# A change to a kernel

A Trainium2 kernel in raw Bass. Each change is traced through the code before it is run; then its result is given, and at the end why.

## The inputs

From the reference program:

~~~python
D_MODEL = 1024
BATCH = 1
SEQ = 256
DEPTH = 2
CTX_LEN = 256
GRID_W = 64
HEAD_DIM = 64
N_HEADS = 8
N_KV_HEADS = 2
GQA = N_HEADS // N_KV_HEADS
ATTN_WIDTH = N_HEADS * HEAD_DIM
KV_WIDTH = N_KV_HEADS * HEAD_DIM
WINDOW = 128
ATTN_BLOCK = 128
ATTN_SCALE = HEAD_DIM ** -0.5
ROPE_BASE = 10000.0
CONV_WIDTH = D_MODEL // 4
GM_WIDTH = D_MODEL // 4
GM_GROUPS = 4
GM_HEAD = GM_WIDTH // GM_GROUPS
CHUNK = 128
MIX_WIDTH = ATTN_WIDTH + CONV_WIDTH + GM_WIDTH
IN_WIDTH = ATTN_WIDTH + 2 * KV_WIDTH + 3 * CONV_WIDTH + 2 * GM_WIDTH
SPLIT_POINTS = (ATTN_WIDTH,
                ATTN_WIDTH + KV_WIDTH,
                ATTN_WIDTH + 2 * KV_WIDTH,
                ATTN_WIDTH + 2 * KV_WIDTH + CONV_WIDTH,
                ATTN_WIDTH + 2 * KV_WIDTH + 2 * CONV_WIDTH,
                ATTN_WIDTH + 2 * KV_WIDTH + 3 * CONV_WIDTH,
                ATTN_WIDTH + 2 * KV_WIDTH + 3 * CONV_WIDTH + GM_WIDTH)
N_GROUPS = 4
EXP_PER_GROUP = 8
TOP_K = 2
MOE_BLOCK = 128
def setup_inputs(seed=0):
    out = dict(first_inputs(seed))
    for name, value in second_inputs(seed + 1).items():
        if name != "x":
            out[name + "_2"] = value
    return out
def setup_inputs(seed=0):
    import zlib
    import numpy as np
    out = dict(_drawn_inputs(seed))
    spreads = {}
    factors = {'attn_sink': 8.0,
     'gm_bs': 5.396,
     'b_rg': 6.98,
     'b_re': 3.906,
     'swa_sinks_2': 8.0,
     'ssm_norm_w_2': 3.565,
     'norm_xq_w_2': 8.0,
     'norm_mem_w_2': 8.0}
    for name, (base, spread) in spreads.items():
        noise = np.random.default_rng([zlib.crc32(name.encode()), seed]).standard_normal(out[name].shape)
        drawn = base * np.exp(spread * noise) if base else spread * noise
        out[name] = __import__('jax').numpy.asarray(drawn.astype(out[name].dtype))
    for name, factor in factors.items():
        out[name] = (out[name] * factor).astype(out[name].dtype)
    return out
~~~

## The kernel

This version passes the check below. Parts that the changes do not touch are left out, as marked.

~~~python
from collections import defaultdict
from contextlib import ExitStack
import numpy as np
import concourse.bass as bass
from concourse import mybir
F32 = mybir.dt.float32
I32 = mybir.dt.int32
ALU = mybir.AluOpType
ACT = mybir.ActivationFunctionType
AX = mybir.AxisListType.X
P = 128
D = 1024
DC = D // P
DEPTH = 2
NX = 2
NH, HD, NKV = 8, 64, 2
GQA = NH // NKV
E = 32
NG, EPG = 4, 8
ALPHA = (2 * DEPTH) ** 0.25
# ... lines 21 to 28 left out
XS_W = SLOT_BLOCKS[0] * P + P
NO_ROW = 4096
# ... lines 31 to 37 stand in the diff
_C = {}
_o = 0
# ... lines 40 to 74 left out
        inv = np.float32(1.0) / (np.float32(10000.0) ** (np.arange(0, 64, 2, dtype=np.float32) / np.float32(64)))
# ... lines 76 to 83 left out
def program(nc, d, ctx):
    def sb(name, shape, dt=F32):
        return ctx.enter_context(nc.sbuf_tensor(name, shape, dt))
    def sem(name):
        return ctx.enter_context(nc.semaphore(name))
    cst = sb("cst", [P, CONST_W])
    ring = sb("ring", [P, RING, DC, 512])
    S = sb("S", [P, 4, D])
    hb = sb("hb", [P, 4, D])
    hT = sb("hT", [P, 4 * D])
    modB = sb("modB", [P, 4, D])
    lnB = sb("lnB", [P, 2, D])
    small = sb("small", [P, 1024])
# ... lines 97 to 104 left out
    SCR = 14900
    scr = sb("scr", [P, SCR])
# ... lines 107 to 123 left out
            return v
    hT8 = hT[:, :].rearrange("p (c t) -> p c t", c=DC)
# ... lines 126 to 133 stand in the diff
    ropet = cv(512)
    vA = cv(4, 128)
# ... lines 136 to 143 left out
    cv = Carve()
# ... lines 145 to 153 left out
    cv = Carve()
# ... lines 155 to 166 left out
    cv = Carve(3072)
# ... lines 168 to 181 left out
    cv = Carve(5120)
# ... lines 183 to 188 left out
    cv = Carve(8192)
    yg = [cv(2, D), cv(2, D)]
    cv = Carve(attn_end)
    ropeu = cv(512)
    vaB = cv(2, 128)
    vbB = cv(2, 512)
    qaT = cv(4, 256)
    kaT = cv(2, 256)
# ... lines 197 to 202 left out
    cv = Carve(attn_end)
    qmT = cv(8, 256)
# ... lines 205 to 211 stand in the diff
    gaB = modB[:, 2, :].rearrange("p (t x) -> p t x", t=2)
    gbB = modB[:, 3, :].rearrange("p (t x) -> p t x", t=2)
    mixB = hb[:, :, :].rearrange("p a b -> p (a b)").rearrange("p (t x) -> p t x", t=2)
    hB = S[:, 2:4, :]
    memV = hb[:, 0:2, :].rearrange("p a (c t) -> p (a c) t", c=4)
    values = hb[:, 2:4, :].rearrange("p a b -> p (a b)")
# ... lines 218 to 225 left out
    rB = lnB[:, 1, 256:512]
# ... lines 227 to 235 left out
    nm = col(32).rearrange("p (t h) -> p t h", t=4)
    rsum = col(32).rearrange("p (t h) -> p t h", t=4)
    rinv = col(32).rearrange("p (t h) -> p t h", t=4)
    mx = col(2)
    snk = col(8)
    esk = col(8)
# ... lines 242 to 255 left out
    cs = col(80)
    eacs = col(16)
# ... lines 258 to 267 left out
    nrm = col(8).rearrange("p (k t) -> p k t", k=4)
# ... lines 269 to 276 left out
    av_full, av_free = sem("av_full"), sem("av_free")
# ... lines 278 to 282 left out
    tp_full, tp_free = sem("tp_full"), sem("tp_free")
    sc_full, sc_free = sem("sc_full"), sem("sc_free")
# ... lines 285 to 298 left out
    c_exp, c_ready = sem("c_exp"), sem("c_ready")
# ... lines 300 to 306 stand in the diff
    w_ready = sem("w_ready")
# ... lines 308 to 333 left out
    def scb(n):
        return ps[:, 6 + n % 2, :]
# ... lines 336 to 383 left out
    def _(pe):
        T = defaultdict(int)
        mm = nc.tensor.matmul
# ... lines 387 to 391 left out
        def av_bank():
            if T["av"] >= 1:
                pe.wait_ge(av_free, T["av"])
            T["av"] += 1
            return av_bank_
        def tp_bank():
            if T["tp"] >= 2:
                pe.wait_ge(tp_free, T["tp"] - 1)
            T["tp"] += 1
            return tpb(T["tp"] - 1)
        def sc_bank():
            if T["sc"] >= 2:
                pe.wait_ge(sc_free, T["sc"] - 1)
            T["sc"] += 1
            return scb(T["sc"] - 1)
        def tile(g):
            pe.wait_ge(ring_full[g % RING], 16 * (g // RING + 1))
            return ring[:, g % RING, :, :]
        def release(g):
            released[g] = (acc_full, T["acc"])
        def need(name, s, n=1):
            T[name] += n
            pe.wait_ge(s, T[name])
        def turn(chunks):
            bank = tp_bank()
            for i, c in enumerate(chunks):
                last = nc.tensor.transpose(bank[:, i * P:(i + 1) * P], c, ident)
            last.then_inc(tp_full, 1)
# ... lines 420 to 422 left out
        def rows_times(lhs, w, cols, n=DC):
            bank = acc_bank()
# ... lines 425 to 465 stand in the diff
                o = HD * (h % 2)
                mm(bank[:, 0:hi(n) - lo(n)], qT[o:o + HD, h // 2, n * P:(n + 1) * P],
                   kT[o:o + HD, h // GQA, lo(n):hi(n)], start=True, stop=True).then_inc(sc_full, 1)
            return score
        for l in range(DEPTH):
# ... lines 471 to 501 left out
            def of_rows(g, t, off, cols):
                w = tile(g)
                rows_times(lambda c: hT8[:, c, t * P:(t + 1) * P], lambda c: w[:, c, off:off + cols], cols)
# ... lines 505 to 585 left out
            def fill(i):
                if l == 0:
                    if i < 17 and i % 3 < 2:
                        product(i // 3, i % 3)
                    elif i < 17:
                        ada(own_at[4 + i // 3])
                    elif i in (19, 21, 23):
                        ada(own_at[9 + (i - 19) // 2])
                    elif i in (20, 22, 24, 26):
                        if i == 20:
                            need("v", v_ready)
                        gate_rows((i - 20) // 2)
                    elif i in (25, 27, 29, 31):
                        ada(next_at + (i - 25) // 2)
                else:
                    if i in (0, 1, 3, 5, 7, 9):
                        product((i + 1) // 2)
                    elif i < 10:
                        ada(own_at[3 + i // 2])
                    elif i < 14:
                        ada(own_at[i - 2])
                    elif i == 14:
# ... lines 608 to 620 stand in the diff
            pe.wait_ge(tp_free, T["tp"])
            if l == 0:
                turn_mod_columns()
            mk_at = g + 2
# ... lines 625 to 631 stand in the diff
            def memory_keys(n):
                for at in range(T["keys"], T["keys"] + n):
# ... lines 634 to 640 left out
                    if q == 1 and c == DC - 1:
                        last.then_inc(sc_full, 1)
                        released[mk_at + k // 2] = (sc_full, T["sc"])
                T["keys"] += n
            def route(t, between=0):
# ... lines 646 to 648 left out
                pe.wait_ge(tp_free, T["tp"])
# ... lines 650 to 850 left out
        for l in range(DEPTH):
# ... lines 852 to 878 left out
            def fill(i):
                stream(T["half"] // 2, T["half"] % 2)
                T["half"] += 1
            pe.wait_ge(tp_free, T["tp"])
# ... lines 883 to 885 left out
            pe.wait_ge(tp_free, T["tp"])
# ... lines 887 to 897 left out
            def running_sums():
# ... lines 899 to 904 left out
                mm(bank[:, 72:80], const("ones"), spf[:, 0, 0:8], start=True, stop=False)
                mm(bank[:, 72:80], const("uincl"), spf[:, 1, 0:8], start=False, stop=True).then_inc(acc_full, 1)
# ... lines 907 to 913 stand in the diff
            for t in range(NX):
                need("qk", qk_ready)
# ... lines 916 to 932 stand in the diff
                for c in (0, 4):
                    turn([xc[:, c + i, t * P:(t + 1) * P] for i in range(4)])
# ... lines 935 to 943 left out
            def out_product(t, n, k, lhs):
                w = tile(out_at + 2 * k + n)
                bank = acc_bank()
                for c in range(DC):
                    last = mm(bank, lhs(c), w[:, c, :], start=(c == 0), stop=(c == DC - 1))
# ... lines 949 to 955 stand in the diff
                bank = acc_bank()
                for h in range(8 * q, 8 * q + 8):
                    o = (h % 8) * HD
                    last = mm(bank[:, o:o + HD], decays[4 * t + h // 4][:, h % 4 * P:(h % 4 + 1) * P],
                              xdt[:, t, h * HD:(h + 1) * HD], start=True, stop=True)
                last.then_inc(acc_full, 1)
# ... lines 962 to 973 stand in the diff
            need("v", v_ready)
# ... lines 975 to 994 left out
            pe.wait_ge(tp_free, T["tp"] - 2)
            out_ssm(0, 0)
            out_ssm(0, 1)
            pe.wait_ge(tp_free, T["tp"])
# ... lines 999 to 1011 left out
            pe.wait_ge(tp_free, T["tp"])
# ... lines 1013 to 1015 left out
            pe.wait_ge(tp_free, T["tp"])
            memory_queries(1, 0)
            memory_queries(1, 1)
            kmT, vm = memory_tile(g + 2)
            def mem_score(n, h):
# ... lines 1021 to 1024 left out
                last.then_inc(sc_full, 1)
            def turn_attended(t):
                need("h", h_ready)
                for c in (0, 4):
# ... lines 1029 to 1037 stand in the diff
            turn_attended(1)
            rows(g + 4, 0, 512)
            pe.wait_ge(tp_free, T["tp"])
# ... lines 1041 to 1045 left out
    def _(sp_):
# ... lines 1047 to 1056 left out
        for l in range(DEPTH):
# ... lines 1058 to 1061 left out
            if l == 0:
                dense(lambda i: tiles[i], 4, baseA[l])
                sp_.dma_start(ident, d["consts"][:, 0:P]).then_inc(ident_in, 16)
                sp_.dma_start(S[:, 0:2, :], d["x"].rearrange("(t p) n -> p t n", p=P)).then_inc(x_in, 16)
                dense(lambda i: tiles[4 + i], 1, baseA[l] + 4)
                sp_.dma_start(S[:, 2:4, :], d["ctx"].rearrange("(t p) n -> p t n", p=P)).then_inc(ctx_in, 16)
                sp_.dma_start(cst[:, P:], d["consts"][:, P:]).then_inc(const_in, 16)
                dense(lambda i: tiles[5 + i], 1, baseA[l] + 5)
                sp_.dma_start(lnB[:, :, :], d["mem_2"].rearrange("(t p) n -> p t n", p=P)).then_inc(mem_rows, 16)
# ... lines 1071 to 1123 left out
        T = defaultdict(int)
# ... lines 1125 to 1255 left out
    def _(act):
        T = defaultdict(int)
        A = nc.scalar.activation
        def copy_turned(out, n, scale=None):
            T["tp"] += 1
            act.wait_ge(tp_full, T["tp"])
            src = tpb(T["tp"] - 1)[:, 0:n * P].rearrange("p (c x) -> p c x", c=n)
            A(out, src, ACT.Copy, scale=1.0 if scale is None else scale).then_inc(tp_free, 1)
        def for_dve(f):
# ... lines 1265 to 1286 stand in the diff
            for i in range(4):
                last = A(hT16[:, out + c + i, t * P:(t + 1) * P], tpb(T["tp"] - 1)[:, i * P:(i + 1) * P], ACT.Copy,
                         scale=wcol[:, k, l, c + i:c + i + 1])
            last.then_inc(tp_free, 1)
        def turned_stream(l, t):
            for c in (0, 4):
                T["tp"] += 1
                act.wait_ge(tp_full, T["tp"])
                for i in range(4):
                    last = A(hT8[:, c + i, t * P:(t + 1) * P], tpb(T["tp"] - 1)[:, i * P:(i + 1) * P], ACT.Identity,
                             bias=modc[:, l, 0, t // 2, c + i:c + i + 1],
                             scale=modc[:, l, 1, t // 2, c + i:c + i + 1])
                last.then_inc(tp_free, 1)
        def root_of_row(t):
            for_dve(lambda: A(rstd[:, t:t + 1], rstd[:, t:t + 1], ACT.Sqrt))
        for l in range(DEPTH):
            nt = 4 if l < DEPTH - 1 else NX
            if l == 0:
                act.wait_ge(c_in, 16)
                A(ce, cact[:, :, :], ACT.Exp, scale=-1.0).then_inc(c_exp, 1)
# ... lines 1307 to 1312 left out
            if l == 0:
# ... lines 1314 to 1316 left out
                last.then_inc(act_to_dve, 1)
# ... lines 1318 to 1324 left out
                act.wait_ge(tp_free, T["tp"])
                for k in range(DEPTH):
                    act.dma_start(memT_d[k], modB[:, 2 * k:2 * k + 2, :].rearrange("p a b -> p (a b)")).then_inc(mem_out, 16)
            for t in range(4):
                if t < nt:
                    copy_turned(qTA[:, :, t * P:(t + 1) * P], 4, QSCALE)
                copy_turned(kTA[:, :, t * P:(t + 1) * P], 2)
# ... lines 1332 to 1343 stand in the diff
                T["tp"] += 1
            def memory_out(dst, bank):
                act.wait_ge(sc_full, T["sc"] + 1)
                A(dst, bank, ACT.Copy).then_inc(sc_free, 1)
# ... lines 1348 to 1362 left out
            act.wait_ge(sc_free, T["sc"])
            act.dma_start(kv_d[l][:, 0:2048], keys_new).then_inc(kv_out, 16)
            B0, K0 = blocks_before[l], slot_blocks_before[l]
            def take_block(k):
# ... lines 1367 to 1369 left out
                A(xs_hi[:, 0, c], bank[:, 384:512], ACT.Copy).then_inc(xs_act, 1)
# ... lines 1371 to 1373 left out
            def expert_tokens(p, index, done):
                at = act.value_load(starts[0:1, index], min_val=0, max_val=SLOT_BLOCKS[l] * P)
                A(xgT[:, p, 0:3, :], xs_lo[:, :, bass.ds(at, P)], ACT.Copy)
                A(xgT[:, p, 3:8, :], xs_hi[:, :, bass.ds(at, P)], ACT.Copy).then_inc(done, 1)
# ... lines 1378 to 1437 left out
            act.wait_ge(sc_free, T["sc"])
            act.dma_start(kv_d[l][:, 2048:4096], values).then_inc(kv_out, 16)
# ... lines 1440 to 1443 left out
        def softplus_exps(i):
# ... lines 1445 to 1449 left out
        def weighted_stream(t, k, n, l):
            for c in (0, 4) if (k, l, t) != (0, 0, 0) else ():
                weighted(0, c, t, k, l)
            A(squares, S[:, t, :], ACT.Square, accum_out=nrm[:, n, t:t + 1]).then_inc(act_to_dve, 1)
            root(n, t)
        def sums_to_memory(l):
            T["tp"] += 1
            act.wait_ge(tp_full, T["tp"])
            A(sum_rows, tpb(T["tp"] - 1)[0:80, 0:P], ACT.Copy).then_inc(tp_free, 1)
            act.wait_ge(tp_free, T["tp"])
            act.dma_start(sums_d[l], sum_rows).then_inc(sums_out, 16)
        def decay_exps(i):
# ... lines 1462 to 1468 left out
        def attended_turned(t):
            for c in (0, 4):
                copy_turned(hT16[:, c:c + 4, t * P:(t + 1) * P], 4)
        for l in range(DEPTH):
            for t in range(NX):
                weighted_stream(t, 0, 0, l)
# ... lines 1475 to 1483 stand in the diff
                for c in (0, 4):
# ... lines 1485 to 1493 stand in the diff
            for c in (0, 4):
# ... lines 1495 to 1497 left out
                weighted(8, c, 1, 2, l)
# ... lines 1499 to 1506 stand in the diff
            root(3, t)
    @block.vector
    def _(dve):
        T = defaultdict(int)
        V = nc.vector
        def step(ins):
            T["dve"] += 1
            ins.then_inc(dve_step, 1)
            dve.wait_ge(dve_step, T["dve"])
        def go(ins):
            T["dve"] += 1
            ins.then_inc(dve_step, 1)
        def done():
            dve.wait_ge(dve_step, T["dve"])
        def tell(ins, s):
            T[s.name] += 1
            ins.then_inc(s, 1)
            dve.wait_ge(s, T[s.name])
        def tt(out, a, b, op):
            return V.tensor_tensor(out, a, b, op)
        def ts(out, a, s1, s2, op0, op1=None):
            if op1 is None:
                return V.tensor_scalar(out, a, s1, None, op0)
            return V.tensor_scalar(out, a, s1, s2, op0, op1)
        def stt(out, a, s, b, op0, op1):
            return V.scalar_tensor_tensor(out=out, in0=a, scalar=s, in1=b, op0=op0, op1=op1)
# ... lines 1533 to 1536 left out
        def read(ins):
            tell(ins, acc_free)
        def by_act(ins=None):
            if ins is None:
                ins = V.tensor_copy(mx[:, 1:2], mx[:, 0:1])
            ins.then_inc(dve_to_act, 1)
            T["a2d"] += 1
            dve.wait_ge(act_to_dve, T["a2d"])
        def rope(out, bank, heads, table, t, halves):
# ... lines 1546 to 1560 left out
            return tt(out, out, ropet[:, 0:heads * HD].rearrange("p (h x) -> p h x", h=heads), ALU.add)
        def av_job():
# ... lines 1563 to 1594 stand in the diff
                    s2 = s.rearrange("p (k l) -> p k l", l=P)
                    step(tt(s2, s2, ck(h, nk // P), ALU.add))
                elif nk <= 256:
                    tell(tt(s, bank[:, 0:nk], m, ALU.add), sc_free)
# ... lines 1599 to 1619 stand in the diff
                k = c // 512
# ... lines 1621 to 1635 left out
        def ask(ins):
            ins.then_inc(dve_to_act, 1)
            T["a2d"] += 1
        def answer():
            dve.wait_ge(act_to_dve, T["a2d"])
# ... lines 1641 to 1671 left out
        for l in range(DEPTH):
# ... lines 1673 to 1677 left out
            def mod_columns(k, n):
                dve.wait_ge(tp_full, n)
                T["tp_free"] = n - 1
                src = tpb(n - 1).rearrange("p (m x) -> p x m", x=32)
                step(V.tensor_copy(modc[:, k, 0, :, :], src[:, 0:2, 0:DC]))
                tell(ts(modc[:, k, 1, :, :], src[:, 0:2, DC:2 * DC], 1.0, None, ALU.add), tp_free)
                if k == 1:
                    g2, b2 = (ln2c[:, i, :].unsqueeze(1).to_broadcast([P, 2, DC]) for i in range(2))
                    tmp = ce.rearrange("p c r -> p r c")
                    step(tt(tmp, modc[:, k, 1, :, :], b2, ALU.mult))
                    step(tt(modc[:, k, 0, :, :], modc[:, k, 0, :, :], tmp, ALU.add))
                    step(tt(modc[:, k, 1, :, :], modc[:, k, 1, :, :], g2, ALU.mult))
                tell(V.tensor_copy(mx[:, 1:2], mx[:, 0:1]), modc_ready)
# ... lines 1691 to 1833 left out
            def beside_last(i):
# ... lines 1835 to 1840 left out
                if 12 <= i:
# ... lines 1842 to 1852 stand in the diff
                    convolve(i - 12, 0)
                if i == 3:
# ... lines 1855 to 1867 stand in the diff
                for t in range(nt):
                    take_gates(t)
            tell(V.tensor_copy(mx[:, 1:2], mx[:, 0:1]), v_ready)
# ... lines 1871 to 1877 stand in the diff
            def into_norm(r):
# ... lines 1879 to 1885 stand in the diff
            dve.wait_ge(gate_in, loads(l, 1))
            for t in range(nt):
# ... lines 1888 to 1895 stand in the diff
                r = 2 * (t // 2)
                step(tt(hb[:, t, :], S[:, t, :], modB[:, r + 1, :], ALU.mult))
# ... lines 1898 to 2131 left out
        for l in range(DEPTH):
            r1 = nrm[:, 0, :]
# ... lines 2134 to 2140 left out
            def take(k):
                bank, what, part = acc_job(), STREAM[k // 2], k % 2
                pair = bank.rearrange("p (a b) -> p a b", a=2)
                r2 = rB.unsqueeze(1).to_broadcast([P, 2, 256])
                if what[0] == "x":
                    m = 2 * int(what[1]) + part
                    read(tt(xp[:, 2 * m:2 * m + 2, 3:259], pair, r2, ALU.mult))
                elif what == "qb":
# ... lines 2149 to 2160 stand in the diff
                    if k == 3:
                        go(ts(y, xp[:, c, 3:259], cwB[:, c, 3:4], cbB[:, c:c + 1], ALU.mult, ALU.add))
# ... lines 2163 to 2165 left out
            v, e_, z_, o_ = sp
            def softplus(i):
                if i == 1:
                    for t in range(NX):
# ... lines 2170 to 2185 stand in the diff
                    step(tt(o_, o_, z_, ALU.mult))
                    step(ts(v, v, 0.0, None, ALU.max))
# ... lines 2188 to 2192 left out
            def beside_a(i):
# ... lines 2194 to 2209 left out
            def beside_b(i):
# ... lines 2211 to 2231 left out
                tell(rope(mixB[:, t, 0:512].rearrange("p (h x) -> p h x", h=NH), bank, NH, rtab, t, 1), qk_ready)
            bank = acc_job()
# ... lines 2234 to 2254 stand in the diff
                w3 = decays[i].rearrange("p (h l) -> p h l", h=4)
# ... lines 2256 to 2339 left out
            def put_m(n, hq, bank, inv):
                out = mixB[:, n, hq * 512:(hq + 1) * 512].rearrange("p (h x) -> p h x", h=2)
# ... lines 2342 to 2349 stand in the diff
                if l + 1 < DEPTH:
# ... lines 2351 to 2415 left out
~~~

## The check

Each version is built for the chip and then run in the instruction-level simulator with its race detector on. The run must end, and the outputs must be finite and agree with the reference within bounds. A version can fail by a data race, a semaphore race, a deadlock, NaN or inf, wrong values, a read of memory that it has not written, or a refusal by the build. The simulator fills memory that was never written with NaN and refuses most reads of bytes that still belong to an earlier tile.

## Change 1, to the kernel above

~~~diff
--- before.py
+++ after.py
@@ -31,7 +31,7 @@
 ADA_TILES = 12
 IN2_TILES, OUT2_TILES, MEM_TILES = 12, 4, 5
 STREAM = ("x0", "qb", "kb", "vb", "x1", "x2", "ga", "gb", "z0", "z1")
-TURNED = ("x0", "x1", "x2", "qb", "kb")
+TURNED = ("x0", "x1", "x2", "qb", "kb", "ga", "gb")
 MEM_K, MEM_V = (16, 17), (18, 19)
 GATE_ROWS, SHIFT_ROWS, LAST_ROWS = slice(4, 6), slice(6, 10), slice(10, 12)
 ORDER_B = (1, 0, 9, 3, 4, 5, 10, 11, 2, 6, 7, 8, 12, 14, 13, 15, 20, 21, 22, 23)
@@ -126,8 +126,8 @@
     hT16 = hT[:, :].rearrange("p (c t) -> p c t", c=16)
     xs_lo = hT[:, 0:3 * XS_W].rearrange("p (c t) -> p c t", c=3)
     cv = Carve()
-    sbuf_s = cv(2, 512)
-    sbuf_p = cv(2, 512)
+    sbuf_s = cv(2, 516)
+    sbuf_p = cv(2, 516)
     sbuf_pT = cv(2, 4, 128)
     attn_end = cv.at
     cv = Carve(attn_end)
@@ -205,7 +205,7 @@
     xpf = xp.rearrange("p a b -> p (a b)")
     xdt = xpf[:, 0:2048].rearrange("p (a b) -> p a b", a=2)
     xds = xpf[:, 2048:3072]
-    mixT = scr[:, 0:2048].rearrange("p (c t) -> p c t", c=DC)
+    residual_rows = sbuf_pT.rearrange("p a b c -> p (a b c)")
     cbm = sbuf_pT.rearrange("p a b c -> p (a b c)")[:, 0:512].rearrange("p (t g l) -> p t g l", t=2, g=2)
     stT = qaT.rearrange("p a b -> p (a b)").rearrange("p (g x) -> p g x", g=2)
     zB = modB[:, 0:2, :]
@@ -300,7 +300,7 @@
     h_ready = sem("h_ready")
     qk_ready = sem("qk_ready")
     nm_ready = sem("nm_ready")
-    p_ready = sem("p_ready")
+    p_ready, p_scaled = sem("p_ready"), sem("p_scaled")
     dve_to_act = sem("dve_to_act")
     act_to_dve = sem("act_to_dve")
     v_ready = sem("v_ready")
@@ -425,41 +425,51 @@
             for c in range(n):
                 last = mm(bank[:, 0:cols], lhs(c), w(c), start=(c == 0), stop=(c == n - 1))
             last.then_inc(acc_full, 1)
-        def attention(units, score, values, nkc, hw, fill=None, step=2):
-            per = 512 // hw
-            for i in range(min(2, len(units))):
+        def turn_weights(i, nkc):
+            turn([sbuf_p[:, i % 2, k * P:(k + 1) * P] for k in range(nkc)])
+        def paired_attention(units, score, values, nkc, fill):
+            T["p"] += len(units)
+            for i in range(2):
                 score(*units[i])
-            T["bank"] = None
-            def turn_weights(i):
+            fill(0)
+            for i in range(0, len(units), 2):
+                n, h = units[i]
+                for k in (i, i + 1):
+                    need("scaled", p_scaled)
+                    turn_weights(k, nkc(n))
+                    turned = T["tp"]
+                    if k == i:
+                        for at in range(i + 2, min(i + 4, len(units))):
+                            score(*units[at])
+                    if k > 0:
+                        fill(k)
+                if h == 0:
+                    T["bank"] = av_bank()
+                pe.wait_ge(tp_free, turned)
+                for b in range(nkc(n)):
+                    for q in range(2):
+                        last = mm(T["bank"][HD * q:HD * q + HD, h // 2 * P:(h // 2 + 1) * P], values(n, h + q, b),
+                                  sbuf_pT[:, q, b, :], start=(b == 0), stop=(b == nkc(n) - 1))
+                if h == NH - 2:
+                    last.then_inc(av_full, 1)
+        def memory_attention(units, score, values, beside):
+            for i in range(2):
+                score(*units[i])
+            for i, (n, h) in enumerate(units):
                 need("p", p_ready)
-                turn([sbuf_p[:, i % 2, k * P:(k + 1) * P] for k in range(nkc(units[i][0]))])
-            def weigh(i):
-                n, h = units[i]
-                if h % per == 0:
+                turn_weights(i, 2)
+                turned = T["tp"]
+                if i + 2 < len(units):
+                    score(*units[i + 2])
+                beside(i)
+                pe.wait_ge(tp_free, turned)
+                if h % 2 == 0:
                     T["bank"] = av_bank()
-                o = (h % per) * hw
-                for k in range(nkc(n)):
-                    last = mm(T["bank"][:, o:o + hw], sbuf_pT[:, i % 2, k, :], values(n, h, k),
-                              start=(k == 0), stop=(k == nkc(n) - 1))
-                if h % per == per - 1:
+                for k in range(2):
+                    last = mm(T["bank"][:, h % 2 * 256:(h % 2 + 1) * 256], sbuf_pT[:, i % 2, k, :], values(h, k),
+                              start=(k == 0), stop=(k == 1))
+                if h % 2 == 1:
                     last.then_inc(av_full, 1)
-            if fill:
-                fill(0)
-            for i in range(0, len(units), step):
-                group = range(i, i + step)
-                turned = []
-                for k in group:
-                    turn_weights(k)
-                    turned.append(T["tp"])
-                    if k == i:
-                        for at in group:
-                            if at + 2 < len(units):
-                                score(*units[at + 2])
-                    if fill and k > 0:
-                        fill(k)
-                for k in group:
-                    pe.wait_ge(tp_free, turned[k - i])
-                    weigh(k)
         def gqa_score(qT, kT, lo, hi):
             def score(n, h):
                 bank = sc_bank()
@@ -608,13 +618,11 @@
                         need("v", v_ready)
                         for t in range(nt):
                             gate_rows(t)
-            attention([(n, h) for n in range(nt) for h in range(NH)],
+            paired_attention([(n, h) for n in range(nt) for h in range(NH)],
                       gqa_score(qTA, kTA, lambda n: 0 if n < NX else 256, lambda n: 512),
                       lambda n, h, k: vA[:, k + (0 if n < NX else 2), (h // GQA) * HD:(h // GQA + 1) * HD],
-                      lambda n: 4 if n < NX else 2, HD, fill)
-            for t in range(nt):
-                need("h", h_ready)
-                turn([hb[:, t, i * P:(i + 1) * P] for i in range(4)])
+                      lambda n: 4 if n < NX else 2, fill)
+            need("h", h_ready, nt)
             need("v", v_ready)
             for t in range(nt):
                 turn([hb[:, t, (6 + i) * P:(7 + i) * P] for i in range(2)])
@@ -625,7 +633,9 @@
             g = mk_at + 2
             def mixed(t):
                 for j in range(2):
-                    of_rows(mk_at - 2 + j, t, 0, 512)
+                    w = tile(mk_at - 2 + j)
+                    rows_times(lambda c: hb[:, t, c * P:(c + 1) * P] if c < 4 else hT8[:, c, t * P:(t + 1) * P],
+                               lambda c: w[:, c, :], 512)
                     if t == nt - 1:
                         release(mk_at - 2 + j)
             T["keys"] = 0
@@ -907,7 +917,7 @@
             def fill_and_sums(i):
                 if i == 8:
                     running_sums()
-                if i == 12:
+                if i == 13:
                     pe.wait_ge(sums_ready, l + 1)
                     nc.tensor.transpose(tp_bank()[0:80, 0:P], cs, ident).then_inc(tp_full, 1)
                 fill(i)
@@ -916,17 +926,18 @@
                 turn([mixB[:, t, i * P:(i + 1) * P] for i in range(4)])
                 turn([mixB[:, t, 512 + i * P:512 + (i + 1) * P] for i in range(2)])
             pe.wait_ge(tp_free, T["tp"])
-            attention([(n, h) for n in range(NX) for h in range(NH)],
-                      gqa_score(qaT, kaT, lambda n: 0, lambda n: (n + 1) * P),
-                      lambda n, h, k: vaB[:, k, (h // GQA) * HD:(h // GQA + 1) * HD], lambda n: n + 1, HD, fill_and_sums)
+            paired_attention([(n, h) for n in range(NX) for h in range(NH)],
+                             gqa_score(qaT, kaT, lambda n: 0, lambda n: (n + 1) * P),
+                             lambda n, h, k: vaB[:, k, (h // GQA) * HD:(h // GQA + 1) * HD], lambda n: n + 1,
+                             fill_and_sums)
             def fox_score(n, h):
                 bank = sc_bank()
                 o = HD * (h % 2)
                 w = (n + 1) * P
                 mm(bank[:, 0:w], qbT[o:o + HD, h // 2, n * P:(n + 1) * P], kbT[o:o + HD, h // 2, 0:w],
                    start=True, stop=True).then_inc(sc_full, 1)
-            attention([(n, h) for n in range(NX) for h in range(NH)], fox_score,
-                      lambda n, h, k: vbB[:, k, h * HD:(h + 1) * HD], lambda n: n + 1, HD, fill)
+            paired_attention([(n, h) for n in range(NX) for h in range(NH)], fox_score,
+                             lambda n, h, k: vbB[:, k, h * HD:(h + 1) * HD], lambda n: n + 1, fill)
             stream(17)
             need("v", v_ready)
             for t in range(NX):
@@ -949,7 +960,7 @@
                 last.then_inc(acc_full, 1)
                 release(out_at + 2 * k + n)
             def out_attended(t, n):
-                out_product(t, n, 0, lambda c: mixT[:, c, t * P:(t + 1) * P])
+                out_product(t, n, 0, lambda c: mixB[:, t, c * P:(c + 1) * P])
             def out_ssm(t, n):
                 out_product(t, n, 1, lambda c: hT16[:, 8 + c, t * P:(t + 1) * P])
             def inside(t, q):
@@ -962,12 +973,10 @@
             def carried(q):
                 bank = acc_bank()
                 mm(bank, xc[:, 10 + q, P:2 * P], stT[:, q, :], start=True, stop=True).then_inc(acc_full, 1)
-            for t in range(NX):
-                need("h", h_ready)
-                for c in (0, 4):
-                    turn([mixB[:, t, (c + i) * P:(c + i + 1) * P] for i in range(4)])
+            need("h", h_ready)
+            out_attended(0, 0)
+            need("h", h_ready)
             pe.wait_ge(tp_free, T["tp"])
-            out_attended(0, 0)
             need("w", w_ready)
             inside(0, 0)
             inside(0, 1)
@@ -1029,9 +1038,9 @@
                     turn([mixB[:, t, (c + i) * P:(c + i + 1) * P] for i in range(4)])
             need("v", v_ready)
             tile(g + 2)
-            attention([(n, h) for n in range(NX) for h in range(4)], mem_score,
-                      lambda n, h, k: vm[:, k, h * 256:(h + 1) * 256], lambda n: 2, 256,
-                      lambda i: turn_attended(0) if i == 6 else None, step=1)
+            memory_attention([(n, h) for n in range(NX) for h in range(4)], mem_score,
+                             lambda h, k: vm[:, k, h * 256:(h + 1) * 256],
+                             lambda i: turn_attended(0) if i == 6 else None)
             released[g + 2] = (av_full, T["av"])
             pe.wait_ge(tp_free, T["tp"])
             rows(g + 3, 0, 512)
@@ -1265,22 +1274,29 @@
             T["d2a"] += 1
             act.wait_ge(dve_to_act, T["d2a"])
             f().then_inc(act_to_dve, 1)
-        def attention(units, nkc, sink, heads, serve=None, after=None):
+        def weights(i, n, h, nk):
+            T["nm"] += 1
+            act.wait_ge(nm_ready, T["nm"])
+            A(sbuf_p[:, i % 2, 0:nk], sbuf_s[:, i % 2, 0:nk], ACT.Exp, bias=nm[:, n, h:h + 1],
+              accum_out=rsum[:, n, h:h + 1]).then_inc(p_ready, 1)
+        def paired_attention(units, nkc, sink, serve, after=None):
+            for i in range(0, len(units), 2):
+                for k in (i, i + 1):
+                    n, h = units[k]
+                    weights(k, n, h, P * nkc(n) + sink)
+                for k in (i, i + 1):
+                    copy_turned(sbuf_pT[:, k % 2, 0:nkc(units[k][0]), :], nkc(units[k][0]))
+                    if after:
+                        after(k)
+                if i > 0:
+                    serve(i - 1)
+                serve(i)
+            serve(len(units) - 1)
+        def memory_attention(units, after):
             for i, (n, h) in enumerate(units):
-                T["nm"] += 1
-                act.wait_ge(nm_ready, T["nm"])
-                nk = P * nkc(n)
-                A(sbuf_p[:, i % 2, 0:nk], sbuf_s[:, i % 2, 0:nk], ACT.Exp, bias=nm[:, n, h:h + 1],
-                  accum_out=rsum[:, n, h:h + 1]).then_inc(p_ready, 1)
-                if sink and i >= heads and (i - 2) % heads == 0:
-                    for_dve(lambda: A(esk, esk, ACT.Exp))
-                if serve:
-                    serve(i)
-                copy_turned(sbuf_pT[:, i % 2, 0:nkc(n), :], nkc(n))
-                if after:
-                    after(i)
-            if sink:
-                for_dve(lambda: A(esk, esk, ACT.Exp))
+                weights(i, n, h, 256)
+                copy_turned(sbuf_pT[:, i % 2, 0:2, :], 2)
+                after(i)
         def weighted(out, c, t, k, l):
             T["tp"] += 1
             act.wait_ge(tp_full, T["tp"])
@@ -1332,12 +1348,10 @@
             def gelu_and_sqrt(i):
                 if i == 2 - l:
                     for_dve(lambda: A(guv[:, 0:nt, :], guv[:, 0:nt, :], ACT.Gelu_apprx_tanh))
-                if i == (6 if l == 0 else 2):
+                if i == (6 if l == 0 else 3):
                     for_dve(lambda: A(rstd[:, 0:nt], rstd[:, 0:nt], ACT.Sqrt))
-            attention([(n, h) for n in range(nt) for h in range(NH)], lambda n: 4 if n < NX else 2, True, NH,
-                      gelu_and_sqrt)
-            for t in range(nt):
-                copy_turned(hT8[:, 0:4, t * P:(t + 1) * P], 4)
+            paired_attention([(n, h) for n in range(nt) for h in range(NH)], lambda n: 4 if n < NX else 2, 1,
+                             gelu_and_sqrt)
             for t in range(nt):
                 copy_turned(hT8[:, 6:8, t * P:(t + 1) * P], 2)
             if l == 0:
@@ -1475,9 +1489,9 @@
             for t in range(NX):
                 copy_turned(qaT[:, :, t * P:(t + 1) * P], 4, QSCALE)
                 copy_turned(kaT[:, :, t * P:(t + 1) * P], 2)
-            attention([(n, h) for n in range(NX) for h in range(NH)], lambda n: n + 1, True, NH, softplus_exps,
-                      lambda i: sums_to_memory(l) if i == 12 else None)
-            attention([(n, h) for n in range(NX) for h in range(NH)], lambda n: n + 1, False, NH, decay_exps)
+            paired_attention([(n, h) for n in range(NX) for h in range(NH)], lambda n: n + 1, 1, softplus_exps,
+                             lambda i: sums_to_memory(l) if i == 13 else None)
+            paired_attention([(n, h) for n in range(NX) for h in range(NH)], lambda n: n + 1, 0, decay_exps)
             silu(xc[:, :, :])
             silu(modB[:, 2:4, :])
             for t in range(NX):
@@ -1485,9 +1499,6 @@
                     copy_turned(xsn[:, t, c * P:(c + 4) * P].rearrange("p (c x) -> p c x", c=4), 4)
             copy_turned(bmn.rearrange("p (c x) -> p c x", c=2), 2)
             A(esk, esk, ACT.Copy).then_inc(act_to_dve, 1)
-            for t in range(NX):
-                for c in (0, 4):
-                    copy_turned(mixT[:, c:c + 4, t * P:(t + 1) * P], 4)
             silu(zB[:, 0, :])
             square_of_ssm(0)
             silu(zB[:, 1, :])
@@ -1499,8 +1510,8 @@
             for_dve(lambda: A(nrm[:, 1, :], nrm[:, 1, :], ACT.Sqrt))
             for t in range(NX):
                 weighted_stream(t, 1, 2, l)
-            attention([(n, h) for n in range(NX) for h in range(4)], lambda n: 2, False, 4,
-                      after=lambda i: attended_turned(0) if i == 6 else None)
+            memory_attention([(n, h) for n in range(NX) for h in range(4)],
+                             lambda i: attended_turned(0) if i == 6 else None)
             attended_turned(1)
         for t in range(NX):
             for_dve(lambda: A(squares, S[:, t, :], ACT.Square, accum_out=nrm[:, 3, t:t + 1]))
@@ -1563,32 +1574,26 @@
             T["av"] += 1
             dve.wait_ge(av_full, T["av"])
             return av_bank_
-        def attention(units, keys, masks, cq, sink, heads, hw, finish, extra=None, scale=None, ck=None):
-            per = 512 // hw
-            lag = min(3, per // 2)
-            def close(i):
-                n, hq = units[i][0], units[i][1] // per
-                hs = slice(hq * per, (hq + 1) * per)
-                dve.wait_ge(p_ready, T["p"] + i + 1)
-                if sink:
-                    step(tt(esk, snk, nm[:, n, hs], ALU.add))
-                    by_act()
-                    step(tt(rsum[:, n, hs], rsum[:, n, hs], esk, ALU.add))
-                step(V.reciprocal(rinv[:, n, hs], rsum[:, n, hs]))
-                bank = av_job().rearrange("p (h x) -> p h x", h=per)
-                finish(n, hq, bank, rinv[:, n, hs].unsqueeze(2).to_broadcast([P, per, hw]))
-            for i, (n, h) in enumerate(units):
-                T["sc"] += 1
-                dve.wait_ge(sc_full, T["sc"])
-                bank = scb(T["sc"] - 1)
-                if i >= 2:
-                    dve.wait_ge(p_ready, T["p"] + i - 1)
+        def score_bank():
+            T["sc"] += 1
+            dve.wait_ge(sc_full, T["sc"])
+            return scb(T["sc"] - 1)
+        def least(n, h, s, sink):
+            step(V.tensor_reduce(mx[:, 0:1], s, AX, ALU.max))
+            if sink:
+                tell(ts(nm[:, n, h:h + 1], mx[:, 0:1], snk[:, h:h + 1], -1.0, ALU.max, ALU.mult), nm_ready)
+            else:
+                tell(ts(nm[:, n, h:h + 1], mx[:, 0:1], -1.0, None, ALU.mult), nm_ready)
+        def paired_attention(units, keys, masks, cq, sink, finish, extra, ck=None):
+            def scores(i):
+                n, h = units[i]
+                bank = score_bank()
                 nk = keys(n)
                 s = sbuf_s[:, i % 2, 0:nk]
-                m = masks(n) if masks else None
-                if scale:
-                    tell(ts(s, bank[:, 0:nk], scale(n), None, ALU.mult), sc_free)
-                elif m is None:
+                m = masks(n)
+                if sink:
+                    go(V.tensor_copy(sbuf_s[:, i % 2, nk:nk + 1], snk[:, h:h + 1]))
+                if m is None:
                     tell(V.tensor_copy(s, bank[:, 0:nk]), sc_free)
                 elif cq is not None:
                     tell(stt(s, bank[:, 0:nk], cq(n, h), m, ALU.subtract, ALU.add), sc_free)
@@ -1599,21 +1604,45 @@
                 else:
                     step(tt(s[:, 0:256], bank[:, 0:256], m, ALU.add))
                     tell(V.tensor_copy(s[:, 256:nk], bank[:, 256:nk]), sc_free)
-                step(V.tensor_reduce(mx[:, 0:1], s, AX, ALU.max))
-                if sink:
-                    tell(ts(nm[:, n, h:h + 1], mx[:, 0:1], snk[:, h:h + 1], -1.0, ALU.max, ALU.mult), nm_ready)
-                else:
-                    tell(ts(nm[:, n, h:h + 1], mx[:, 0:1], -1.0, None, ALU.mult), nm_ready)
-                if i >= per and (i - lag) % per == per - 1:
-                    close(i - lag)
-                if extra and i % 2 == 0:
-                    for at in range(max(i - 1, 0), i + 1):
-                        extra(at)
-            if extra:
-                extra(len(units) - 1)
-            for i in range(len(units) - lag, len(units)):
-                if i % per == per - 1:
-                    close(i)
+                done()
+                least(n, h, s, sink)
+            def scaled(i):
+                n, h = units[i]
+                p = sbuf_p[:, i % 2, 0:keys(n)]
+                dve.wait_ge(p_ready, T["p"] + i + 1)
+                step(V.reciprocal(rinv[:, n, h:h + 1], rsum[:, n, h:h + 1]))
+                tell(ts(p, p, rinv[:, n, h:h + 1], None, ALU.mult), p_scaled)
+            for i in range(0, len(units), 2):
+                for k in (i, i + 1):
+                    scores(k)
+                for k in (i, i + 1):
+                    scaled(k)
+                if i > 0:
+                    extra(i - 1)
+                extra(i)
+                if i > 0 and units[i][1] == 0:
+                    finish(units[i][0] - 1, av_job())
+            extra(len(units) - 1)
+            finish(units[-1][0], av_job())
+            T["p"] += len(units)
+        def memory_attention(units, scale, finish):
+            def close(i):
+                n, h = units[i]
+                hs = slice(h - 1, h + 1)
+                dve.wait_ge(p_ready, T["p"] + i + 1)
+                step(V.reciprocal(rinv[:, n, hs], rsum[:, n, hs]))
+                finish(n, h // 2, av_job().rearrange("p (h x) -> p h x", h=2),
+                       rinv[:, n, hs].unsqueeze(2).to_broadcast([P, 2, 256]))
+            for i, (n, h) in enumerate(units):
+                bank = score_bank()
+                if i >= 2:
+                    dve.wait_ge(p_ready, T["p"] + i - 1)
+                s = sbuf_s[:, i % 2, 0:256]
+                tell(ts(s, bank[:, 0:256], scale(n), None, ALU.mult), sc_free)
+                least(n, h, s, False)
+                if i >= 2 and i % 2 == 0:
+                    close(i - 1)
+            close(len(units) - 1)
             T["p"] += len(units)
         def moments(t, src, width):
             for c in range(0, width, 512):
@@ -1842,11 +1871,11 @@
                     take_rows(i - 4)
                 if i == 1:
                     gelu()
-                if i == 2:
+                if i == 3:
                     answer()
                     gate_moments((0, 1))
                     root()
-                if i == 4:
+                if i == 5:
                     answer()
                     gate_norm()
                 if i in (12, 13):
@@ -1855,13 +1884,13 @@
                     dve.wait_ge(ln2_in, 32)
                 if i in (3, 5):
                     step(affine(i // 2 - 1, lnB[:, 0, :], lnB[:, 1, :]))
-            def put_rows(n, hq, bank, inv):
-                tell(tt(hb[:, n, 0:512].rearrange("p (h x) -> p h x", h=NH), bank, inv, ALU.mult), av_free)
+            def put_turned(n, bank):
+                tell(V.tensor_copy(hb[:, n, 0:512], bank), av_free)
                 tell(V.tensor_copy(mx[:, 1:2], mx[:, 0:1]), h_ready)
             dve.wait_ge(par_in, par_a(l))
-            attention([(n, h) for n in range(nt) for h in range(NH)], lambda n: 512 if n < NX else 256,
+            paired_attention([(n, h) for n in range(nt) for h in range(NH)], lambda n: 512 if n < NX else 256,
                       lambda n: (const("z1", 256), const("ge", 256), None, None)[n],
-                      None, True, NH, HD, put_rows, beside_first if l == 0 else beside_last)
+                      None, True, put_turned, beside_first if l == 0 else beside_last)
             if l == 0:
                 add_bias(3)
             else:
@@ -1871,7 +1900,7 @@
             tell(V.tensor_copy(mx[:, 1:2], mx[:, 0:1]), mixed_out)
             if l == 0:
                 tell(V.tensor_copy(mx[:, 1:2], mx[:, 0:1]), cols_ready)
-                mod_columns(1, 1 + 8 + 5 + (nt + 4) + NH * nt + 2 * nt + 1)
+                mod_columns(1, 1 + 8 + 5 + (nt + 4) + NH * nt + nt + 1)
             def logits(t):
                 bank = acc_job()
                 read(tt(lg[:, t, :], bank[:, 0:36], rb, ALU.add))
@@ -1879,7 +1908,7 @@
                 if r == 0:
                     dve.wait_ge(ln1_in, 32 * (l + 1))
                     dve.wait_ge(shift_in, loads(l, 2))
-                shift, scale, x = modB[:, 2 * r, :], modB[:, 2 * r + 1, :], hb[:, nt - 1, :]
+                shift, scale, x = modB[:, 2 * r, :], modB[:, 2 * r + 1, :], residual_rows
                 step(stt(x, scale, 1.0, lnS[:, 1, :], ALU.add, ALU.mult))
                 step(tt(shift, shift, x, ALU.add))
                 step(stt(scale, scale, 1.0, lnS[:, 0, :], ALU.add, ALU.mult))
@@ -1888,8 +1917,8 @@
                 for j in range(2):
                     c = slice(j * 512, (j + 1) * 512)
                     bank = acc_job()
-                    read(tt(hb[:, t, c], bank, lnB[:, t // 2, c] if l == 0 else modB[:, 2, c], ALU.mult))
-                    step(stt(S[:, t, c], S[:, t, c], ALPHA, hb[:, t, c], ALU.mult, ALU.add))
+                    read(tt(residual_rows[:, c], bank, lnB[:, t // 2, c] if l == 0 else modB[:, 2, c], ALU.mult))
+                    step(stt(S[:, t, c], S[:, t, c], ALPHA, residual_rows[:, c], ALU.mult, ALU.add))
                     if j == 0 and t < 2 * rows_of(l) and t % 2 == 0:
                         into_norm(t // 2)
                 step(whiten(t))
@@ -2149,12 +2178,15 @@
                     read(stt(qbT[:, 2 * part:2 * part + 2, :], pair, QSCALE, r2, ALU.mult, ALU.mult))
                 elif what == "kb":
                     read(tt(kbT[:, 2 * part:2 * part + 2, :], pair, r2, ALU.mult))
+                elif what[0] == "g":
+                    gate = (gaB if what == "ga" else gbB).rearrange("p t (c q) -> p c t q", c=4)
+                    read(tt(gate[:, 2 * part:2 * part + 2, :, :], bank.rearrange("p (c t q) -> p c t q", c=2, t=2),
+                            rB.rearrange("p (t q) -> p t q", t=2).unsqueeze(1).to_broadcast([P, 2, 2, P]), ALU.mult))
                 elif what[0] == "z":
                     j = int(what[1])
                     read(ts(zB[:, part, j * 512:(j + 1) * 512], bank, r1[:, part:part + 1], None, ALU.mult))
                 else:
-                    read(ts({"vb": vbB, "ga": gaB, "gb": gbB}[what][:, part, :], bank, r1[:, part:part + 1], None,
-                            ALU.mult))
+                    read(ts(vbB[:, part, :], bank, r1[:, part:part + 1], None, ALU.mult))
             def conv(j, k):
                 for c in range(4 * j, 4 * j + 4):
                     y = xc[:, c, :]
@@ -2170,16 +2202,17 @@
                         step(tt(v[:, t, :], fbd[:, t, :], bfd, ALU.add))
                     step(ts(v[:, :, 0:8], v[:, :, 0:8], -1.0, None, ALU.mult))
                     step(ts(e_, v, -1.0, None, ALU.mult))
-                    by_act(tt(e_, e_, v, ALU.max))
-                    by_act()
-                if i == 2:
+                    ask(tt(e_, e_, v, ALU.max))
+                    ask(V.tensor_copy(mx[:, 1:2], mx[:, 0:1]))
+                if i == 3:
+                    answer()
                     step(ts(z_, e_, 2.0, None, ALU.add))
                     step(V.reciprocal(z_, z_))
                     step(tt(z_, z_, e_, ALU.mult))
                     step(tt(e_, z_, z_, ALU.mult))
                     step(ts(o_, e_, 1.0 / 17, 1.0 / 15, ALU.mult, ALU.add))
-                if i in (3, 5):
-                    for k in (13, 11, 9, 7) if i == 3 else (5, 3, 1):
+                if i in (4, 5):
+                    for k in (13, 11, 9, 7) if i == 4 else (5, 3, 1):
                         step(tt(o_, o_, e_, ALU.mult))
                         step(ts(o_, o_, 1.0 / k, None, ALU.add))
                 if i == 7:
@@ -2234,21 +2267,19 @@
             read(V.tensor_copy(rB, bank[:, 0:256]))
             take(0)
             dve.wait_ge(par_in, par_b(l))
-            def put_a(n, hq, bank, inv):
-                out = mixB[:, n, 0:512].rearrange("p (h x) -> p h x", h=NH)
-                tell(tt(out, bank, inv, ALU.mult), av_free)
-            attention([(n, h) for n in range(NX) for h in range(NH)], lambda n: (n + 1) * P,
+            def put_a(n, bank):
+                tell(V.tensor_copy(mixB[:, n, 0:512], bank), av_free)
+            paired_attention([(n, h) for n in range(NX) for h in range(NH)], lambda n: (n + 1) * P,
                       lambda n: const("causal") if n == 0 else const("gt", 256),
-                      None, True, NH, HD, put_a, beside_a)
+                      None, True, put_a, beside_a)
             take(7)
             take(8)
             dve.wait_ge(sums_in, 16 * 3 * (l + 1))
-            def put_b(n, hq, bank, inv):
-                out = mixB[:, n, 512:1024].rearrange("p (h x) -> p h x", h=NH)
-                tell(tt(out, bank, inv, ALU.mult), av_free)
-            attention([(n, h) for n in range(NX) for h in range(NH)], lambda n: (n + 1) * P,
+            def put_b(n, bank):
+                tell(V.tensor_copy(mixB[:, n, 512:1024], bank), av_free)
+            paired_attention([(n, h) for n in range(NX) for h in range(NH)], lambda n: (n + 1) * P,
                       lambda n: const("causal") if n == 0 else const("z1", 256),
-                      lambda n, h: cs[:, 64 + 8 * n + h:65 + 8 * n + h], False, NH, HD, put_b, beside_b,
+                      lambda n, h: cs[:, 64 + 8 * n + h:65 + 8 * n + h], False, put_b, beside_b,
                       ck=lambda h, k: key_sums[:, 0:k, h, :])
             def masked(i):
                 t, q4 = i // 4, i % 4
@@ -2342,8 +2373,7 @@
                 tell(tt(out, bank, inv, ALU.mult), av_free)
                 if hq == 1:
                     tell(V.tensor_copy(mx[:, 1:2], mx[:, 0:1]), h_ready)
-            attention([(n, h) for n in range(NX) for h in range(4)], lambda n: 256, None, None, False, 4, 256, put_m,
-                      scale=lambda n: nrm[:, 2, n:n + 1])
+            memory_attention([(n, h) for n in range(NX) for h in range(4)], lambda n: nrm[:, 2, n:n + 1], put_m)
             for t in range(NX):
                 for n in range(2):
                     residual(t, n)
~~~

### Trace

1. Hunks in order.
- `TURNED` gains "ga" and "gb".
- `sbuf_s` and `sbuf_p` widen to 516. `mixT` goes, and `residual_rows` names all of `sbuf_pT`.
- New semaphore `p_scaled`.
- PE: `paired_attention` and `memory_attention` replace `attention`. Four row turns of `hb` go, `mixed` reads `hb` for c < 4, the sums transpose moves from 12 to 13, and `out_attended` reads `mixB`.
- ACT: `weights`, paired order, esk exponentials and `mixT` copies removed.
- DVE: sink column, `scaled`, `put_turned`, `put_a`, `put_b`, transposed gates, softplus by `ask`/`answer`, and `mod_columns` count reduced by nt.

2. Scratch. The old `attn_end` is 1024 + 1024 + 1024 = 3072 and the new one is 1032 + 1032 + 1024 = 3088. `residual_rows` is therefore columns 2064 to 3087. `cv = Carve(3072)` still has its literal, so its first 16 columns overlap the tail of `sbuf_pT`. What lies there, and when it is live, is left out. Two `Carve()` calls also start at 0, so these regions are reused by phase. No overlap in time is shown, nor is the remaining room below `SCR`.

3. Score buffers. Does `scores(2)` overwrite `sbuf_s[:, 0]` under ACT's exponential of unit 0? The DVE order is scores 0, scores 1, scaled 0, scaled 1, then extra. `scaled(0)` executes `dve.wait_ge(p_ready, T["p"] + i + 1)`, a wait for 1, before `scores(2)`. The same holds at unit 14, where `scaled(12)` waits for 13. The sink column is issued by `go` and `done()` stands before `least`, so `nm_ready` follows both writes. Width 512 + 1 fits 516. The exponential sees sink minus max, which is what esk used to add to `rsum`.

4. Probabilities. `scaled` rewrites `p` in place and tells `p_scaled`; PE runs `need("scaled", p_scaled)` before each turn. ACT's `weights(2)` overwrites slot 0 after `copy_turned` of unit 0 waited on `tp_full`, which follows PE's read. PE adds `T["p"] += len(units)` once, so `memory_attention` later waits on the correct total.

5. Progress. First pair: PE issues scores 0 and 1 and fill 0, then waits for scaled 0. DVE's `scaled(1)` needs only ACT's exponentials, and these need `nm_ready`. PE turns 0, scores 2 and 3 (DVE freed 0 and 1), turns 1, then runs fill 1. Pair 8: scaled 8 and 9 precede `finish(0, av_job())`. PE turns 8 and 9 before `av_bank()`, which waits for that `av_free`. The last unit closes with `finish(units[-1][0], av_job())`. No cycle appears there.

6. The sums transpose. PE transposes after turn 13, and ACT's `after(13)` follows copy 13, so the `tp` orders agree. ACT cannot start `weights(14)` before that, so `sums_ready` must come by `extra(12)`. The line that tells it is left out; softplus ends at 7 and `running_sums` is at 8.

7. PSUM of the weighted values. Outputs are [64, 128] at partitions 0 and 64, with columns `h // 2 * P`. The first matmul of each q clears bits in its own two quadrants only. By the Trainium skill's PSUM page, groups in different quadrants of one bank are independent. Earlier columns are complete and keep their data. Row h*64 + d lands at partition 64*(h%2) + d of chunk h//2, which is the order `mixed` and `out_attended` read by chunk.

8. Transposed gates. For "ga" part 1 the bank is [128, 2 chunks, 2 tiles, 128], and the output view takes chunks 2 and 3 with tile step 512. `rB` is split as (t q), giving the per-token factor. Shapes agree at [P, 2, 2, 128], one PSUM input and one SBUF input. The elementwise gating code is left out; equal layouts suit a product.

9. Counts. PE loses nt turns of `hb`, ACT loses nt copies, and `mod_columns` drops `2 * nt` to `nt`. In the second part four mix turns and four copies go together. `need("h", h_ready, nt)` takes the nt increments that `put_turned` makes. PE's reads of `hb` in `mixed(t)` end before DVE's `hb[:, t, :]` rewrite, since the acc bank wait stands between.

10. `residual_rows` and PE. The last reads of `sbuf_pT` are matmuls whose `av_full` DVE awaits in the final `finish`. `into_norm` uses it as a temporary only after the `step` that consumed j = 0. Each use is stepped.

11. Softplus. `ask(tt(e_, e_, v, ALU.max))` then `ask(...)` drops the wait between the two ACT answers. Does ACT's second instruction read the first one's result? Its lines in `softplus_exps` are left out. The DVE series uses `e_` as one exponential, so a second independent exponential is consistent, but this is not shown. `answer()` at 3 waits for both.

12. Memory attention. Close ran at even i with lag 1; now `close(i - 1)` for i = 2, 4, 6 and `close(7)` last. The sequence matches `h % 2 == 1` on PE.

13. The removed writers. The old DVE code had `step(tt(esk, snk, nm[:, n, hs], ALU.add))` and ACT had `A(esk, esk, ACT.Exp)`. Both are gone, four sites in all. Is `esk` still read? Yes: ACT keeps `A(esk, esk, ACT.Copy).then_inc(act_to_dve, 1)` after the second paired attention. It is a signal, but it reads [128, 8] of SBUF first. The only printed definition is `esk = col(8)`, a column carve of `small`, and no printed line now writes those bytes. In the old version eight head sinks per tile had been written many times before this point. An initial clear of `small` could stand in the omitted lines; `mx` is copied as a signal too. None is shown.

14. Weighing. The pairing, counts, layouts and banks close on printed lines. Literal 3072, the `sums_ready` position and the softplus pair stay possible only through omitted code. The printed fault is the orphaned read: ACT's first `A(esk, esk, ACT.Copy)` would meet memory that nothing wrote. Unless an unseen clear covers `small`, the run is expected to stop there; a pass would rest on such a clear.

Verdict before the run: it reads memory that it has not written, or goes out of bounds (chance of passing: 45 in 100).

### Result

The version read memory that it had not written, or went out of bounds.

~~~text
RuntimeError: Attempt to read data for sbuf tensor small (id: 13) accessed memory that's uninitialized
~~~

## Trying a fix

Step 13 found it: tensor `small` (id 13) holds `esk = col(8)`, and `A(esk, esk, ACT.Copy)` reads it unwritten. The signal needs a written, ordered source of eight columns: `rsum[:, 0, :]`, which ACT's exponentials fill before it in each layer.

~~~diff
--- before.py
+++ after.py
@@ -1499,5 +1499,5 @@
                     copy_turned(xsn[:, t, c * P:(c + 4) * P].rearrange("p (c x) -> p c x", c=4), 4)
             copy_turned(bmn.rearrange("p (c x) -> p c x", c=2), 2)
-            A(esk, esk, ACT.Copy).then_inc(act_to_dve, 1)
+            A(esk, rsum[:, 0, :], ACT.Copy).then_inc(act_to_dve, 1)
             silu(zB[:, 0, :])
             square_of_ssm(0)
~~~

All eight values of `rsum[:, 0, :]` come from units 0 to 7 of either paired attention, and the later `p_ready`, `p_scaled`, `tp_full` chain orders them before the read. Queue position and `act_to_dve` count stay the same, and `esk` is now only written. Remaining risks are faults the stop hid: the 16 columns shared with `Carve(3072)`, and left-out writers of `mixB` while `out_attended` still reads it. Chance of passing: 77 in 100.

The patched version passed the check.

The run confirms that the read of unwritten bytes is gone and that neither fault the forecast feared stops the check; the patched version was not run on a chip. The patch removes the read that the check refuses: the copy keeps its place and its increment, and reads sums that ACT has already written. No printed line uses the values that the copy passes on, so as far as the printed lines show the program computes the same with and without the patch, and the patch only quiets the check. It gives up no part of the change. The forecast's risk over writers of `mixB` was a guess at left-out lines.

## Why change 1 failed

The ground is the message: here a read of never-written SBUF is refused. The message does not name the instruction; that it is the copy follows from the repair, which alters only what that line reads and passes.

Before the change, DVE wrote `esk` with `step(tt(esk, snk, nm[:, n, hs], ALU.add))`, and ACT rewrote it with `A(esk, esk, ACT.Exp)`, both many times before this copy.

A chip would likely take no harm: in the changed version no printed line but this copy reads `esk`, and as far as the printed lines show only the increment matters.

The trace in hindsight. The trace's expectation was right, and step 13 decided it, finding the surviving reader after its writers went.

Step 13 says "Both are gone, four sites in all". The removed lines that write `esk` are three: one DVE add and two ACT exponentials. The fourth removed line that names it, the one on `rsum`, only reads it. The step also says "no printed line now writes those bytes"; the copy itself writes them, but only after its own first read.

Step 1 says "Four row turns of `hb` go". The removed loop ran `nt` times, four in the first layer and two in the second.

Steps 2, 6, 8 and 11 left points to omitted lines. The result settles step 13's doubt: no clear of `small` covered the bytes read. The literal 3072 of step 2 also stands in the patched version, whose run also settles the `sums_ready` and softplus doubts for the simulator only.

To carry over. When a change removes the computation that fills a small buffer, search for every remaining use of its name, including an instruction kept only for its semaphore increment. Its operand must still be written before it is read.
